# Hybrid transformer layer: MoBA and mLSTM-style attention heads, norms, gated feed-forward block

A Trainium2 kernel in Tile, and a series of changes to it. Each change is traced through the code, then its result is given.

The first phase walks `UNITS`: `load_pair` brings weight blocks into the R ring on sync, `split_unit` makes high and low parts in the W ring, and three-matmul products feed two kinds of attention heads, the gates and the output projection. The second phase, `ffn`, walks `ITEMS`: `gc` groups and `gu` tiles form the gated hidden block from `bq` operands with seven-product schemes, and `ds` items multiply it by the down weights and add into `h1d`, the last one into rows loaded from it. Between the two, `gc_run` transposes its result into `ht`, sixteen transfers regroup it into `fa`, and `gc_hid` splits that into the operands in `hb`. Rings A, A4, R, W and X have fixed slot counts; the framework tracks every read and write of a tile, adds all semaphores, and hands slots of one tag out in code order. `plan` and `at` set priorities, which choose among ready work.

## The inputs

The reference program's inputs, by name, type and shape:

~~~text
x: float32 [1, 512, 1024]
norm_mix_g: float32 [1, 1024]
w_in: float32 [1, 1024, 5640]
conv_w: float32 [1, 4, 1024]
b_igate: float32 [1, 4]
b_fgate: float32 [1, 4]
mlstm_norm_g: float32 [1, 512]
w_proj_a: float32 [1, 512, 1024]
w_proj_b: float32 [1, 512, 1024]
w_out: float32 [1, 1024, 1024]
norm_ffn_g: float32 [1, 1024]
w_gate_up: float32 [1, 1024, 5632]
w_down: float32 [1, 2816, 1024]
norm_final_g: float32 [1024]
~~~

## The kernel

This version passes the check below. Parts that the changes do not touch are left out, as marked.

~~~python
from contextlib import ExitStack
import numpy as np
import concourse.bass as bass
import concourse.tile as tile
from concourse import mybir
from concourse._compat import with_exitstack
F32 = mybir.dt.float32
F32R = mybir.dt.float32r
BF16 = mybir.dt.bfloat16
AF = mybir.ActivationFunctionType
ALU = mybir.AluOpType
AX = mybir.AxisListType.X
P = 128
S = 512
D = 1024
KT = D // P
AH = 8
BH = 4
DFF = 2816
FT = DFF // P
EPS = 1e-6
NEG = -1e30
NEGM = -3e38
SETS = {AF.Exp: 6, AF.Ln: 6, AF.Silu: 18, AF.Sigmoid: 2}
QA, KA, VA, QKB, VB, OB, IB, FB, GA, GB = 0, 512, 1024, 1536, 2560, 3072, 3584, 3588, 3592, 4616
G1, G2, G3, CV, MG, GBIAS = 0, 8, 16, 24, 56, 60
NV = 61
NWARM = 9
C_ID, C_TRI, C_HM, C_MM = 0, 128, 256, 260
NC_ = C_MM + 128
RS = [slice(0, 512), slice(512, 896), slice(896, 1280), slice(1280, 1792)]
RW = 1792
KR = [(0, slice(0, 512)), (1, slice(0, 384)), (2, slice(0, 256)), (2, slice(256, 384))]
WO = (0, 4, 1, 5, 2, 6, 3, 7)
FEAT = np.array([256 * a + 32 * WO.index(m) + j for m in range(KT) for a in range(4) for j in range(32)])
def _unit_order():
    u = []
    u += [("q", 0), ("q", 1), ("k", 0), ("k", 1), ("q", 2), ("q", 3)]
    u += [("va", 0), ("va", 1), ("va", 2), ("va", 3), ("k", 2), ("k", 3)]
    u += [("ob", 0), ("ob", 1)]
    u += [("vb", i) for i in range(4)]
    for h in (0, 2):
        u += [("qkb", h), ("qkb", 4 + h), ("qkb", h + 1), ("qkb", 5 + h)]
    u += [("ob", 2), ("ob", 3)]
    u += [("ga", m) for m in range(8)]
    u += [("gb", m) for m in range(8)]
    u += [("p", m) for m in range(8)]
    u += [("wo", m) for m in WO]
    return u
UNITS = _unit_order()
NGEN = len(UNITS)
NG = 5
H_OFF, L_OFF, S_OFF, U_OFF, E_OFF, O_OFF, D_OFF, S4_OFF, R_OFF, RD_OFF = 1800, 800, 3800, 0, 3000, 1500, 1500, 10000, 1440, 1360
GH, GL, GS, BLD, HLD = 5000, 4000, 6500, 16000, 16000
GLD = {"S1": ("W11", 22000), "S3": ("W11", 21000), "W11": ("W11", 14000), "W12": ("W12", 14000), "W22": ("W22", 16000)}
PRE = 120
ITEMS = [("gc", 0)]
for _j in range(1, NG):
    ITEMS += [("gc", _j), ("ds", _j - 1)]
ITEMS += [("gu", _j) for _j in range(4 * NG, FT)] + [("ds", NG - 1)]
@with_exitstack
def hybrid_layer_kernel(ctx: ExitStack, tc, xT, wall, wgc, wgu, wds, wdl, g3v, vecs, wgates, consts, rope, out):
    nc = tc.nc
    V, A, T = nc.vector, nc.scalar, nc.tensor
    NA, NA4, NR, NW = 33, 9, 8, 10
    NX = 2
    cst = ctx.enter_context(tc.tile_pool(name="cst", bufs=1))
    act = ctx.enter_context(tc.tile_pool(name="act", bufs=NA))
    sm = ctx.enter_context(tc.tile_pool(name="sm", bufs=6))
    psum = ctx.enter_context(tc.tile_pool(name="ps", bufs=2, space=bass.MemoryType.PSUM))
    dram = ctx.enter_context(tc.tile_pool(name="dr", bufs=1, space=bass.MemoryType.DRAM))
    cnt = [0]
    def nm(p="t"):
        cnt[0] += 1
        return f"{p}{cnt[0]}"
    def slot(dt=F32, name="a"):
        return act.tile([P, S], dt, name=nm(name), tag="A")
    def slot4(dt=F32, name="f"):
        return act.tile([P, 4, S], dt, name=nm(name), tag="A4", bufs=NA4)
    def blk(dt=F32, name="b", raw=False):
        t = dict(tag="R", bufs=NR) if raw else dict(tag="W", bufs=NW)
        return act.tile([P, 2 * S], dt, name=nm(name), **t)
    def blk2(dt=F32, name="b", raw=False):
        return blk(dt, name, raw).rearrange("p (x c) -> p x c", x=2)
    def mmb():
        return psum.tile([P, S], F32, name=nm("mm"), tag="mm", bufs=3)
    def sb():
        return psum.tile([P, S], F32, name=nm("s"), tag="S", bufs=3)
    def accb():
        return psum.tile([P, S], F32, name=nm("acc"), tag="acc", bufs=2)
    def small(shape, name="sm", dt=F32):
        return sm.tile(shape, dt, name=nm(name), tag="sm%d" % shape[-1])
    f = lambda t: t.bitcast(F32)
    ph = {"set": None, "load": None, "ins": [], "manual": True}
    raw_ins = lambda i: getattr(i, "ins", i)
    def table(set_id):
        if ph["set"] == set_id:
            return
        with ExitStack() as es:
            for i in ph["ins"]:
                es.enter_context(tc.issue_after(i))
            ld = A.add_instruction(
                mybir.InstLoadActFuncSet(name=nc.get_next_instruction_name(), act_func_set_id=set_id)
            )
        ph.update(set=set_id, load=raw_ins(ld), ins=[])
    def act_(out_, in_, func, **kw):
        if func not in SETS:
            return A.activation(out_, in_, func, **kw)
        table(SETS[func])
        if ph["manual"]:
            return A.activation(out_, in_, func, **kw)
        with tc.issue_after(ph["load"]):
            i = A.activation(out_, in_, func, **kw)
        ph["ins"].append(raw_ins(i))
        return i
    def split_hl(src, name="h", dst=None):
        h, l = dst or (slot(F32R, name + "h"), slot(F32R, name + "l"))
        act_(h, src, AF.Copy)
        V.tensor_tensor(l, src, f(h), op=ALU.subtract)
        return h, l
    quads = {}
    def pair4(key, i):
        if i % 2 == 0:
            quads[key] = slot4(F32R, key)
        o = 2 * (i % 2)
        return quads[key][:, o, :], quads[key][:, o + 1, :]
# ... lines 127 to 129 left out
    NU = len(UNITS)
    LOOK = 2
    def load_pair():
        p = wstate["pair"]
        if p * 2 >= NU:
            return
        for u in (2 * p, 2 * p + 1):
            raw[u] = blk(name="raw", raw=True)
            nc.sync.dma_start(raw[u], wall[u])
        wstate["pair"] += 1
    def split_unit():
        u = wstate["split"]
        wstate["split"] += 1
        whl[u] = split_hl(raw.pop(u), dst=(blk(F32R, "wh"), blk(F32R, "wl")))
        if u % 2 == 1:
            load_pair() if u < NGEN - 4 else st["load"](1)
    def mm3(ps, wh, wl, wk, rh, rl, start, stop):
        n = len(wk)
        for j, k in enumerate(wk):
            c = slice(k * P, (k + 1) * P)
            T.matmul(ps, wh[:, c], rh[j], start=start and j == 0, stop=False)
            T.matmul(ps, wl[:, c], rh[j], start=False, stop=False)
            T.matmul(ps, wh[:, c], rl[j], start=False, stop=stop and j == n - 1)
    man = ExitStack()
    man.enter_context(tc.manual_schedule())
    warm = cst.tile([P, 1], F32, name="warm")
# ... lines 156 to 158 left out
    zero = cst.tile([P, S], BF16, name="zero")
# ... lines 160 to 163 left out
    vec = cst.tile([P, NV], F32, name="vec")
    nc.scalar.dma_start(vec, vecs)
    t0 = [slot4(name="raw0") for _ in range(2)]
    xs = [slot(name="x") for _ in range(KT)]
    for k in range(KT):
        for j in (0, 2) if k == 0 else (0,):
            c = slice(j * P, (j + 2) * P if k == 0 else S)
            nc.sync.dma_start(t0[k // 4][:, k % 4, c], wall[k // 2, :, (k % 2) * S : (k % 2 + 1) * S][:, c])
            if j == 0:
                nc.sync.dma_start(xs[k], xT[k])
    wstate["pair"] = 2
    wstate["split"] = 4
    load_pair()
    con = cst.tile([P, NC_], F32, name="con")
    nc.sync.dma_start(con, consts)
    gw = slot(name="gw").rearrange("p (k c) -> p k c", c=64)
    nc.sync.dma_start(gw, wgates)
    cosr, sinr = slot(name="cos"), slot(name="sin")
    nc.sync.dma_start(cosr, rope[0])
    nc.sync.dma_start(sinr, rope[1])
    col = lambda i: vec[:, i : i + 1]
    ident = con[:, C_ID : C_ID + P]
    ones = cst.tile([P, P], F32, name="ones")
    V.memset(ones, 1.0)
    epsc = cst.tile([P, 1], F32, name="epsc")
    V.memset(epsc, EPS)
    onesr = cst.tile([P, P], F32R, name="onesr")
# ... lines 191 to 195 left out
    def add_sq(key, src, k):
        if k == 0:
            ssum[key] = slot(name="sq")
            act_(ssum[key], src, AF.Square)
            return
        s = slot(name="sq")
        act_(s, src, AF.Square)
        V.tensor_tensor(ssum[key], ssum[key], s, op=ALU.add)
    gws = []
    def split_gw():
        for j in range(2):
            t = slot(F32R, "gws").rearrange("p (k x c) -> p k x c", k=4, x=2)
            split_hl(gw[:, 4 * j : 4 * j + 4, :], dst=(t[:, :, 0, :], t[:, :, 1, :]))
            gws.extend(t[:, k] for k in range(4))
    w0h, w0l = ([slot4(F32R, "w0") for _ in range(2)] for _ in range(2))
    ps0 = [mmb(), mmb(), accb(), accb()]
    for k in range(KT):
# ... lines 213 to 245 left out
    mask2 = cst.tile([P, 2 * P], F32, name="mask2")
# ... lines 247 to 249 left out
    def newton(r, v, new):
        t = new()
        V.tensor_tensor(t, r, r, op=ALU.mult)
        V.scalar_tensor_tensor(t, t, -0.5, v, op0=ALU.mult, op1=ALU.mult)
        V.scalar_tensor_tensor(t, t, 1.5, r, op0=ALU.add, op1=ALU.mult)
        return t
    def columns(row, dst, n=1):
        d = dram.tile([n, S], F32, name=nm("row"))
        nc.gpsimd.dma_start(d, row)
        for h in range(n):
            nc.gpsimd.dma_start(dst[:, :, h], d[h].rearrange("(j p) -> p j", p=P))
    def rstd_rows(ssq, ones, c=slice(0, S)):
        n = c.stop - c.start
        ps = sb()
        for j, q in enumerate(ssq):
            T.matmul(ps[:, :n], ones, q[:, c], start=j == 0, stop=j == len(ssq) - 1)
        v, r = slot(name="v")[:, :n], slot(name="r")[:, :n]
        act_(r, ps[:, :n], AF.Ln, scale=1.0 / D, bias=epsc)
        V.tensor_scalar(v, ps[:, :n], 1.0 / D, EPS, op0=ALU.mult, op1=ALU.add)
        act_(r, r, AF.Exp, scale=-0.5)
        return newton(r, v, lambda: slot(name="rn")[:, :n])
    bulk = []
    def advance(n=1):
        for _ in range(n):
            while bulk:
                try:
                    next(bulk[0])
                    break
                except StopIteration:
                    bulk.pop(0)
    def drain(g=None):
        while bulk and (g is None or g in bulk):
            advance()
    def add(g):
        bulk.append(g)
        return g
    def fill(n=1, mid=None):
        for _ in range(n):
# ... lines 288 to 295 left out
            kind, i = UNITS[u]
            g = run[kind](i, *whl.pop(u))
            next(g, None)
            if mid:
# ... lines 300 to 304 left out
    def proj(wh, wl):
        ps = mmb()
        mm3(ps, wh, wl, range(8), uh, ul, True, True)
        return ps
    st = {}
    def run_qk(kind):
        def fn(i, wh, wl):
            ps = proj(wh, wl)
            yield
            z = slot(name="z")
            act_(z, ps, AF.Copy)
            zqk[(kind, i)] = z
        return fn
# ... lines 318 to 322 left out
    def rope_group(kind, g):
# ... lines 324 to 334 left out
        sd = dram.tile([4, P, S], F32, name=nm("sd"))
# ... lines 336 to 359 left out
    def gate_group(g):
# ... lines 361 to 368 left out
        vb = cst.tile([P, 2, 4], F32, name=nm("vb"))
# ... lines 370 to 376 left out
        def products(ps, t, units):
            c = slice(t * P, (t + 1) * P)
            for j, (wh, wl) in units:
                for e in range(2):
                    k = 2 * j + e
                    h, l = wh[:, S * e : S * e + S], wl[:, S * e : S * e + S]
                    T.matmul(ps, uh[k][:, c], h, start=k == 0, stop=False)
                    T.matmul(ps, uh[k][:, c], l, start=False, stop=False)
                    T.matmul(ps, ul[k][:, c], h, start=False, stop=k == KT - 1)
# ... lines 386 to 422 left out
    def flush():
        for _ in range(len(pend)):
            pend.pop(0)()
    conv = {}
    qkm = {}
    def run_qkb(i, wh, wl):
        ps = proj(wh, wl)
        yield
        z = slot(name="zc")
        V.tensor_tensor(z, ps, rb, op=ALU.mult)
        add(conv_taps(i, z))
    def conv_taps(i, z):
        a = slot(name="cv")
        w = lambda j: col(CV + 4 * i + j)
        V.tensor_scalar(a, z, w(3), None, op0=ALU.mult)
        for s_ in (1, 2, 3):
            V.scalar_tensor_tensor(
                a[:, s_:], z[:, : S - s_], w(3 - s_), a[:, s_:], op0=ALU.mult, op1=ALU.add
            )
        conv[i] = a
        yield
    run["qkb"] = run_qkb
    def silu_batch(idx):
        for i in idx:
            a = conv[i]
            act_(a, a, AF.Silu)
        table(SETS[AF.Exp])
        for i in idx:
            if i < 4:
                st["qk", i] = slot4(F32R, "qk")
            t, o = st["qk", i % 4], 2 * (i // 4)
            qkm[i] = split_hl(conv.pop(i), dst=(t[:, o, :], t[:, o + 1, :]))
            yield
    gz = {}
    def run_g(kind):
        def fn(i, wh, wl):
            ps = proj(wh, wl)
            yield
            z = slot(name=kind)
            if kind == "ob" and i >= 2:
                act_(z, ps, AF.Copy)
            else:
                V.tensor_tensor(z, ps, rb, op=ALU.mult)
            gz[(kind, i)] = z
        return fn
# ... lines 468 to 470 left out
    def run_p(m, wh, wl):
# ... lines 472 to 476 left out
        yield
        ga, gb = gz.pop(("ga", m)), gz.pop(("gb", m))
        act_(ga, ga, AF.Sigmoid)
        act_(gb, gb, AF.Sigmoid)
# ... lines 481 to 486 left out
    h1d = dram.tile([4, P, D], F32, name="h1d")
    ng2 = cst.tile([P, KT], F32, name="ng2")
    def load_xr():
        m = WO[len(xr)]
        t = act.tile([P, S], F32, name=nm("xr"), tag="X", bufs=NX)
        nc.sync.dma_start(t, xT[m])
        xr.append(t)
    bq = {}
    ut = {}
    HS = S // 2
    def bop(o, k):
        if o < 6:
            t = bq[(o // 2, k // 2)].rearrange("p x c -> p (x c)")
            b = 1024 * (k % 2) + HS * (o % 2)
            return t[:, b : b + HS], t[:, b + 512 : b + 512 + HS]
        t = bq[(3, 0)][:, k, :]
        return t[:, 0:HS], t[:, HS:S]
    def bpair(q, k):
        if (q, k // 2) not in bq:
            bq[(q, k // 2)] = slot4(F32R, "bq")
        t = bq[(q, k // 2)]
        return t[:, 2 * (k % 2), :], t[:, 2 * (k % 2) + 1, :]
    trq = []
    def residual():
        while trq:
            n, h = trq.pop(0)
            if n % 4 == 0:
                st["ht"] = slot4(name="ht").rearrange("p j (b e) -> p j b e", e=P)
            o = st["ht"].rearrange("p j b (n e) -> p (j b) n e", e=32)
            V.transpose(o[:, :, n % 4, :], h.rearrange("p (b e) -> p b e", e=32))
            if n % 4 == 3:
                c = 32 * (n - 3)
                for a in range(4):
                    nc.gpsimd.dma_start(
                        h1d[:, :, 256 * a + c : 256 * a + c + P].rearrange("t (b i) c -> i t b c", i=32),
                        st["ht"][32 * a : 32 * a + 32],
                    )
    def run_wo(i, wh, wl):
# ... lines 525 to 543 left out
        else:
            k = m - 4
            u = ut.pop(k)
            v = slot(name="v1")
            V.tensor_scalar(v[:, 0:HS], a, g, None, op0=ALU.mult)
# ... lines 549 to 555 left out
            if k == 0:
                bq[(3, 0)] = slot4(F32R, "bq")
            split_hl(u[:, 0:HS], dst=bop(6, k))
        add_sq(2, h, WO.index(m))
    run["wo"] = run_wo
    sw = {}
    def wpair():
        return blk2(F32R, "w"), blk2(F32R, "w")
    def gu_load(i):
        i -= 4 * NG
        w11 = slot(name="w11")
        nc.sync.dma_start(w11, wgu[i][:, 1024:1536])
        s13 = blk2(name="s13", raw=True)
        nc.sync.dma_start(s13, wgu[i][:, None, 0:512].to_broadcast([P, 2, 512]))
        nc.gpsimd.dma_start(s13, wgu[i][:, 512:1536].rearrange("p (x c) -> p x c", x=2), accum_op=ALU.add)
        r = blk2(name="raw", raw=True)
        nc.sync.dma_start(r, wgu[i].rearrange("p (x c) -> p x c", x=4)[:, 1:4:2])
        sw["gu", 4 * NG + i] = {"w11": w11, "r": r, "s13": s13}
    def gc_load(c, w):
        g = sw.setdefault(("gc", c), {})
        x, add_ = {"W11": (2, None), "S1": (0, 1), "W12": (3, None), "S3": (0, 2), "W22": (1, None)}[w]
        g["raw", w] = [blk(name="raw", raw=True) for _ in range(2)]
        for j, t in enumerate(g["raw", w]):
            nc.sync.dma_start(t, wgc[c, x][:, j * D : j * D + D])
        for j, t in enumerate(g["raw", w]):
            if add_:
                nc.gpsimd.dma_start(t, wgc[c, add_][:, j * D : j * D + D], accum_op=ALU.add)
    clock = {"at": {}, "end": 0}
    def plan():
        t = 0
        LONG = {"W12": 4, "LAST": 1, "W22": 4, "S4": 5}
        seq = [(ITEMS[0], "W11")]
        for j, x in enumerate(ITEMS):
            if j == len(ITEMS) - 1:
                seq += [(x, w) for w in ("S1", "S2", "W12", "S3", "LAST", "W22", "S4")]
                continue
            y = ITEMS[j + 1]
            seq += [(x, w) for w in (("S2", "S1") if x[0] == "gu" else ("S1", "S2")) + ("W12", "S3")]
            if x[0] == "gu" or y[0] == "gu":
                seq += [(y, "W11"), (x, "S4"), (x, "W22")]
            else:
                seq += [(x, "S4"), (x, "W22"), (y, "W11")]
        for x, w in seq:
            clock["at"][x, w] = t
            if x == ITEMS[-1]:
                t += 1360 * LONG.get(w, 2)
            else:
                t += {"gc": 5440, "gu": 1440, "ds": 2720}[x[0]]
        clock["end"] = t
    def at(key, w, off=0):
        t = clock["at"][key, w] + off
        tc.cur_priority = clock["base"] + (t if t > 0 else t // PRE)
    def gu_prep(i):
# ... lines 609 to 611 left out
        def hl(w, src, dst):
            at(key, w, -H_OFF)
            act_(dst[0], src, AF.Copy)
            at(key, w, -L_OFF)
            V.tensor_tensor(dst[1], src, f(dst[0]), op=ALU.subtract)
            return dst
        g["W11"] = hl("W11", w11, (slot(F32R, "w11h"), slot(F32R, "w11l")))
        h, l = hl("S1", s13, wpair())
        g["S1"], g["S3"] = (h[:, 0, :], l[:, 0, :]), (h[:, 1, :], l[:, 1, :])
        at(key, "S2", -S_OFF)
        V.tensor_tensor(s13[:, 0, :], s13[:, 0, :], w11, op=ALU.add)
        V.tensor_tensor(s13[:, 1, :], s13[:, 0, :], r[:, 1], op=ALU.add)
        h, l = hl("S2", s13, wpair())
        g["S2"], g["S4"] = (h[:, 0, :], l[:, 0, :]), (h[:, 1, :], l[:, 1, :])
        h, l = hl("W12", r, wpair())
        g["W22"], g["W12"] = (h[:, 0, :], l[:, 0, :]), (h[:, 1, :], l[:, 1, :])
    GC_W = ("W11", "S1", "S2", "W12", "S3", "S4", "W22")
    def gc_prep(c):
# ... lines 630 to 632 left out
        for w in GC_W:
            src = raw_({"S2": "S1", "S4": "S1"}.get(w, w))
            g[w] = []
            for j, t in enumerate(src):
                h, l = blk(F32R, "w"), blk(F32R, "w")
                at(key, w, 2720 * j - GH)
                act_(h, t, AF.Copy)
                at(key, w, 2720 * j - GL)
                V.tensor_tensor(l, t, f(h), op=ALU.subtract)
                g[w].append((h, l))
            for n, a in (("S1", "W11"), ("S2", "W12")):
                if w != ("S1" if n == "S1" else "W12"):
                    continue
                for j in range(2):
                    at(key, "S2" if n == "S1" else "S3", 2720 * j - GS)
                    V.tensor_tensor(raw_("S1")[j], raw_("S1")[j], raw_(a)[j], op=ALU.add)
    def gc_run(c):
        key = ("gc", c)
        g = sw.pop(key)
        two = range(2)
        def product(ps, w, o, first=False):
# ... lines 654 to 664 left out
        def done(w, t):
            at(key, w, 4080 + 1360 * t)
        def copies(ps, w, name):
            r = []
            for t in two:
                done(w, t)
                r.append(slot(name=name))
                act_(r[t], ps[t], AF.Copy)
            return r
        X = [mmb() for _ in two]
        product(X, "W11", 0, first=True)
        a = copies(X, "W11", "ga")
        Z = [sb() for _ in two]
        product(Z, "S1", 1, first=True)
        x3 = copies(Z, "S1", "gx")
        product(X, "S2", 4)
        b = copies(X, "S2", "gb")
        if c == 0:
            second_norm(key)
        rg = st["rg"]
        Y = [accb() for _ in two]
        product(Y, "W12", 2, first=True)
        for t in two:
            done("W12", t)
            V.tensor_tensor(a[t], Y[t], a[t], op=ALU.subtract)
        product(X, "S3", 5)
        for t in two:
            done("S3", t)
            V.tensor_tensor(x3[t], X[t], x3[t], op=ALU.add)
            act_(x3[t], x3[t], AF.Silu, scale=rg[:, t + 2 : t + 3])
        ht = slot4(name="ht").rearrange("p j (b h e x) -> p (j b) h e x", h=2, e=32, x=2)
        def turn(t, u, s):
            V.tensor_tensor(u, u, s, op=ALU.mult)
            V.transpose(ht[:, :, t // 2, :, t % 2], u.rearrange("p (b e) -> p b e", e=32))
        product(Z, "S4", 3)
        for t in two:
            done("S4", t)
            V.tensor_tensor(b[t], Z[t], b[t], op=ALU.add)
            at(key, "W22", 1360 * t)
            turn(t + 2, b[t], x3[t])
        product(X, "W22", 6)
        for t in two:
            done("W22", t)
            s = slot(name="gs")
            act_(s, X[t], AF.Silu, scale=rg[:, t : t + 1])
            turn(t, a[t], s)
        at(key, "W22", 5440 + 3000)
        fa = hid_t[c] = slot4(name="fa")
        for i in range(4):
            for j in range(4):
                nc.gpsimd.dma_start(
                    fa[32 * j : 32 * j + 32, i, :], ht[32 * i : 32 * i + 32, 4 * j : 4 * j + 4].rearrange("p b h e x -> p (b h e x)")
                )
    hid_t = {}
    def gc_hid(c):
        fa = hid_t.pop(c).rearrange("p a (F e) -> p F a e", F=4)
        v = lambda t: t.rearrange("p (a e) -> p a e", a=4)
        qs = slot(name="hq")
        for i in range(2):
            at(("ds", c), "W11", 8000 * i - HLD)
            e, o = fa[:, 2 * i], fa[:, 2 * i + 1]
            (eA, eB), (oA, oB) = ((x[:, :, 0:64], x[:, :, 64:128]) for x in (e, o))
            q_ = qs[:, HS * i : HS * i + HS]
            t = slot(name="hs")
            lo, hi = v(t[:, A_]), v(t[:, B_])
            V.tensor_tensor(hi, oB, eB, op=ALU.subtract)
            V.tensor_tensor(eB, eA, eB, op=ALU.add)
            V.tensor_tensor(lo, eB, oB, op=ALU.subtract)
            V.tensor_tensor(v(q_), oA, lo, op=ALU.subtract)
            p0, p1 = ((slot(F32R, "ac"), slot(F32R, "ac")) for _ in range(2))
            for n, c_ in enumerate((A_, B_)):
                x, (h, l) = (eA, eB)[n], (v(y[:, c_]) for y in p0)
                act_(h, x, AF.Copy, scale=-1.0)
                V.scalar_tensor_tensor(l, x, -1.0, f(h), op0=ALU.mult, op1=ALU.subtract)
                split_hl((oA, oB)[n], dst=tuple(v(y[:, c_]) for y in p1))
            p2 = split_hl(t, "ac")
            q = slot(F32R, "ac")
            split_hl(q_, dst=(q[:, A_], q[:, B_]))
            ops = [(p[0][:, c_], p[1][:, c_]) for p in (p0, p1, p2) for c_ in (A_, B_)]
            hb[c].append(ops + [(q[:, A_], q[:, B_])])
    def second_norm(key):
        at(key, "S2")
        hl = split_hl(ssum[2], "sq")
        at(key, "W12", -1)
        rb2 = st["rb2"] = rstd_rows(hl, onesr)
        rc, nrc = st["rc"], st["nrc"] = [cst.tile([P, 4], F32, name=n_) for n_ in ("rc2", "nrc2")]
        columns(rb2[0:1, :], rc.rearrange("p (j h) -> p j h", h=1))
        V.tensor_scalar(nrc, rc, -1.0, None, op0=ALU.mult)
        rg = st["rg"] = cst.tile([P, 4], F32, name="rg2")
        d = dram.tile([1, S], F32, name=nm("row"))
        nc.gpsimd.dma_start(d, rb2[0:1, :])
        nc.gpsimd.dma_start(rg.rearrange("p (h x) -> p h x", x=2), d[0].rearrange("(h p x) -> p h x", h=2, x=2))
        residual()
    def ds_load(n):
        g = sw["ds", n] = {"w": {}}
        for j, k in enumerate(("W11", "W21", "W22", "W12")):
            g[k] = blk(name="raw", raw=True)
            nc.sync.dma_start(g[k], wds[n, j])
        if n == NG - 1:
            for k in range(LK):
                raw["dl", k] = blk(name="raw", raw=True)
                nc.sync.dma_start(raw["dl", k], wdl[k])
    DS_W = ("W11", "S1", "S2", "W12", "S3", "S4", "W22")
    def ds_prep(n):
        key = ("ds", n)
        g = sw[key]
        w = g["w"]
        for k in DS_W if n < NG - 1 else DS_W[:3] + (0, 1) + DS_W[3:5] + DS_W[:4:-1]:
# ... lines 773 to 775 left out
            if k[0] == "S":
                a, b = {"S1": ("W21", "W22"), "S2": ("S1", "W11"), "S3": ("W11", "W21"), "S4": ("S2", "W12")}[k]
                at(key, k, -S_OFF if k != "S4" or n < NG - 1 else -S4_OFF)
                g[k] = blk(name="sw")
                V.tensor_tensor(g[k], g[a], g[b], op=ALU.add)
# ... lines 781 to 785 left out
    def prod(ps, w, o, first=False):
        wh, wl = w
        for k in range(4):
            c = slice(k * P, (k + 1) * P)
            bh, bl = bop(o, k)
            T.matmul(ps, wh[:, c], bh, start=first and k == 0, stop=False, skip_group_check=not first)
            T.matmul(ps, wl[:, c], bh, start=False, stop=False, skip_group_check=not first)
            T.matmul(ps, wh[:, c], bl, start=False, stop=k == 3, skip_group_check=not first)
    A_, B_ = slice(0, HS), slice(HS, S)
    def gu_first(i):
        key = ("gu", i)
        g = sw[key]
        at(key, "W11")
        g["X"] = mmb()[:, 0:HS]
        prod(g["X"], g["W11"], 0, first=True)
        at(key, "W11", R_OFF)
        g["s"] = slot(name="s12")
        act_(g["s"][:, A_], g["X"], AF.Copy)
    def gu_main(i):
# ... lines 805 to 810 left out
        act_(s12[:, B_], x, AF.Copy)
        at(key, "S1")
        z = g["Z"] = sb()[:, 0:HS]
        prod(z, g["S1"], 1, first=True)
        at(key, "S1", R_OFF)
        gt = g["t"] = slot(name="gt")
        act_(gt[:, B_], z, AF.Copy)
        at(key, "W12")
        y = accb()[:, 0:HS]
        prod(y, g["W12"], 2, first=True)
        at(key, "W22", U_OFF)
        u = g["u"] = slot(name="up")
        V.tensor_tensor(u[:, A_], y, s12[:, A_], op=ALU.subtract)
        at(key, "S3")
        prod(x, g["S3"], 5)
        at(key, "S3", R_OFF)
        V.tensor_tensor(gt[:, B_], x, gt[:, B_], op=ALU.add)
    hb = [[] for _ in range(NG)]
    hid = []
    def gu_last(i):
        key = ("gu", i)
        g = sw.pop(key)
        x, z, t, u, s12 = g["X"], g["Z"], g["t"], g["u"], g["s"]
        rb2 = st["rb2"]
# ... lines 835 to 852 left out
    def ds_prod(ps, w, n, o, t, first=False):
        wh, wl = w
        c = slice(t * P, (t + 1) * P)
        for k in range(2):
            bh, bl = (x[:, c] for x in hb[n][k][o])
            d = slice(k * S, (k + 1) * S)
            T.matmul(ps, bh, wh[:, d], start=first and k == 0, stop=False, skip_group_check=not first)
            T.matmul(ps, bh, wl[:, d], start=False, stop=False, skip_group_check=not first)
            T.matmul(ps, bl, wh[:, d], start=False, stop=k == 1, skip_group_check=not first)
    LK = FT - 4 * NG
    DL = []
    def dl_prep(k):
        at(ITEMS[-1], "W12", -H_OFF)
        DL.append(split_hl(raw.pop(("dl", k)), dst=(blk(F32R, "w"), blk(F32R, "w"))))
    def ds_run(n):
        key = ("ds", n)
        w = sw.pop(key)["w"]
        r, nr = ([st[x][:, t : t + 1] for t in range(4)] for x in ("rc", "nrc"))
        Lo, Hi = slice(0, S), slice(S, D)
        to = lambda t, c, s: nc.gpsimd.dma_start(h1d[t][:, c], s, accum_op=ALU.add)
        two = range(2)
        X = [mmb() for t in two]
        s1, s2, x3 = [], [], []
        for t in two:
            at(key, "W11", 1360 * t)
            ds_prod(X[t], w["W11"], n, 0, t, first=True)
            at(key, "W11", 1360 * t + RD_OFF)
            s1.append(slot(name="s1"))
            act_(s1[t], X[t], AF.Copy, scale=r[t])
        Z = [sb() for t in two]
        for t in two:
            at(key, "S1", 1360 * t)
            ds_prod(Z[t], w["S1"], n, 1, t, first=True)
            at(key, "S1", 1360 * t + RD_OFF)
            x3.append(slot(name="x3"))
            act_(x3[t], Z[t], AF.Copy, scale=r[t + 2])
# ... lines 889 to 894 left out
        for t in two:
            at(key, "W12", 1360 * t)
            y = accb()
            ds_prod(y, w["W12"], n, 2, t, first=True)
            at(key, "W12", 1360 * t + D_OFF)
            V.scalar_tensor_tensor(s1[t], y, r[t], s1[t], op0=ALU.mult, op1=ALU.subtract)
            to(t, Lo, s1[t])
        for t in two:
            at(key, "S3", 1360 * t)
            ds_prod(X[t], w["S3"], n, 5, t)
            at(key, "S3", 1360 * t + D_OFF)
            V.scalar_tensor_tensor(x3[t], X[t], r[t + 2], x3[t], op0=ALU.mult, op1=ALU.add)
            to(t + 2, Hi, x3[t])
# ... lines 908 to 921 left out
    def ds_end():
        n = NG - 1
        key = ("ds", n)
        w = sw.pop(key)["w"]
        r, nr = ([st[x][:, t : t + 1] for t in range(4)] for x in ("rc", "nrc"))
        two = range(2)
        g3, hs = st["h"]
        ss = {}
        U = 1360
        v_ = lambda: small([P, 1], "v1")
        def add_(t, j, ps, c, d=slice(0, S)):
            h = hs[t][j][:, d]
            return V.scalar_tensor_tensor(h, ps[:, d], c, h, op0=ALU.mult, op1=ALU.add)
        def square(t, j, d=slice(0, S)):
            s = v_()
            act_(slot(name="sq")[:, d], hs[t][j][:, d], AF.Square, scale=D**-0.5, accum_out=s)
            ss.setdefault(t, []).append(s)
        def rstd(t, w_, o):
            at(key, w_, o - 600)
            *s, e = ss[t]
            z, v, q = v_(), v_(), v_()
            i = V.tensor_scalar(z, s[0], s[-1] if len(s) > 1 else 0.0, EPS, op0=ALU.add, op1=ALU.add)
            at(key, w_, o)
            act_(q, e, AF.Ln, bias=z)
            V.tensor_tensor(v, e, z, op=ALU.add)
            return q, v, (i, act_(q, q, AF.Exp, scale=-0.5))
        def apply(t, q, j):
            V.scalar_tensor_tensor(hs[t][j], hs[t][j], q, g3[j], op0=ALU.mult, op1=ALU.mult)
            act_(hs[t][1 - j], hs[t][1 - j], AF.Copy, scale=q)
            for e in (j, 1 - j):
                (nc.scalar if t == 3 and e != j else nc.sync).dma_start(out[t][:, e * S : e * S + S], hs[t][e])
        def times_g(t, j):
            V.tensor_tensor(hs[t][j], hs[t][j], g3[j], op=ALU.mult)
        def last(ps, t, j, first=False, d=slice(0, S)):
            q, c = slice(t * P, (t + 1) * P), slice(j * S + d.start, j * S + d.stop)
            for k in range(LK):
                (ah, al), (wh, wl) = hid[k], DL[k]
                g = dict(skip_group_check=not first)
                T.matmul(ps[:, d], ah[:, q], wh[:, c], start=first and k == 0, stop=False, **g)
                T.matmul(ps[:, d], ah[:, q], wl[:, c], start=False, stop=False, **g)
                T.matmul(ps[:, d], al[:, q], wh[:, c], start=False, stop=k == LK - 1, **g)
        qs = []
        X, Z = [mmb() for t in two], [sb() for t in two]
        for t in two:
            at(key, "W11", U * t)
            ds_prod(X[t], w["W11"], n, 0, t, first=True)
            at(key, "S2", U * t)
            add_(t, 0, X[t], nr[t])
        for t in two:
            at(key, "S1", U * t)
            ds_prod(Z[t], w["S1"], n, 1, t, first=True)
        for t in two:
            at(key, "S2", U * t)
            ds_prod(X[t], w["S2"], n, 4, t)
            at(key, "W12", U * t)
            add_(t + 2, 0, X[t], nr[t + 2])
        for t in two:
            at(key, "W12", 2 * U * t)
            y = accb()
            last(y, t, 0, first=True)
            ds_prod(y, w["W12"], n, 2, t)
            at(key, "W12", 2 * U * (t + 1) + D_OFF)
            add_(t, 0, y, r[t])
            square(t, 0)
        for t in two:
            at(key, "S3", U * t)
            ds_prod(X[t], w["S3"], n, 5, t)
            at(key, "S3", U * t + D_OFF)
            add_(t + 2, 1, X[t], r[t + 2])
        for t in two:
# ... lines 992 to 1023 left out
        with tc.issue_after(raw_ins(i[1])):
            apply(1, qs[1], 1)
        y = accb()
        lo, hi = slice(0, HS), slice(HS, S)
        at(key, "S4", 2 * U)
        last(y, 3, 1, first=True, d=lo)
        at(key, "S4", 3 * U)
        add_(3, 1, y, nr[3], lo)
        square(3, 1, lo)
        at(key, "S4", 5 * U // 2)
        ds_prod(Z[1], w["S4"], n, 3, 1)
        last(Z[1], 3, 0)
        at(key, "S4", 9 * U // 2 + 200)
        add_(3, 0, Z[1], nr[3])
        square(3, 0)
        at(key, "S4", 9 * U // 2)
        last(y, 3, 1, first=True, d=hi)
        at(key, "S4", 5 * U + 200)
        i = add_(3, 1, y, nr[3], hi)
        square(3, 1, hi)
        with tc.issue_after(raw_ins(i)):
            apply(2, qs[2], 0)
        q, v, i = rstd(3, "S4", 5 * U + 800)
        with tc.issue_after(raw_ins(i[0])):
            times_g(3, 0)
        apply(3, newton(q, v, v_), 1)
    def end_load():
        g3 = [act.tile([P, S], F32, name=nm("g3"), tag="X", bufs=NX) for _ in range(2)]
        hs = [[slot(name="h1") for _ in range(2)] for _ in range(4)]
        for j in range(2):
            nc.sync.dma_start(g3[j], g3v[j * S : (j + 1) * S].partition_broadcast(P))
        for t in range(4):
            for j in range(2):
                nc.sync.dma_start(hs[t][j], h1d[t][:, j * S : (j + 1) * S])
        st["h"] = g3, hs
    def ffn():
        plan()
        prep = {"gc": gc_prep, "gu": gu_prep, "ds": ds_prep}
        steps = []
        for kind, n in ITEMS:
            steps += [(kind, n, w) for w in ("W11", "S1", "W12", "S3", "W22")] if kind == "gc" else [(kind, n, None)]
        def load(n, timed=False):
            for _ in range(n):
                kind, i, w = steps.pop(0)
                if timed:
                    at((kind, i), GLD[w][0] if w else "W11", -(GLD[w][1] if w else BLD))
                if w:
                    gc_load(i, w)
                else:
                    {"ds": ds_load, "gu": gu_load}[kind](i)
        def upto(t):
            while steps and ITEMS.index(steps[0][:2]) <= t:
                load(1, True)
        def prepare(t):
            if t < len(ITEMS):
                kind, n = ITEMS[t]
                if kind == "ds":
                    gc_hid(n)
                prep[kind](n)
        st["load"] = load
        while pos[0] < NGEN - 1:
            fill(1)
        c = tc.cur_priority
        clock["base"] = c + 60
        upto(1)
        prepare(0)
        tc.cur_priority = c
        fill(1)
        for t, (kind, n) in enumerate(ITEMS):
            upto(t + 2)
            prepare(t + 1)
            if kind == "gc":
                gc_run(n)
            elif t == len(ITEMS) - 1:
                ds_end()
            elif kind == "ds":
                ds_run(n)
                if ITEMS[t + 1][0] == "gu":
                    gu_first(ITEMS[t + 1][1])
            else:
                gu_main(n)
                if n == FT - 2:
                    end_load()
                if ITEMS[t + 1][0] == "gu":
                    gu_first(ITEMS[t + 1][1])
                gu_last(n)
    rb = rstd_rows([ssum[1]], ones)
    V.tensor_tensor(cosr, cosr, rb, op=ALU.mult)
    V.tensor_tensor(sinr, sinr, rb, op=ALU.mult)
    pg = sb()
    for k in range(KT):
# ... lines 1115 to 1117 left out
    rt = cst.tile([P, 4], F32, name="rt")
# ... lines 1119 to 1136 left out
    scr = dram.tile([BH, RW], F32, name="scr")
    cS = cst.tile([P, 16], F32, name="cS")
    def gates():
# ... lines 1140 to 1163 left out
        for b in range(4):
            nc.gpsimd.dma_start(scr[:, RS[b]], rr[b])
        columns(cr, cS.rearrange("p (j h) -> p j h", h=4), BH)
    fill(1)
# ... lines 1168 to 1175 left out
    def moba_a(h, b):
        qs, k1, k2 = stacks[("qs", h)], stacks[("ks1", h)], stacks[("ks2", h)]
        sums = small([P, 2], "su")
        if b == 0:
            ps = sb()
            cols = (slice(0, P), slice(P, 3 * P))
            for t in range(2):
# ... lines 1183 to 1185 left out
                T.matmul(o, qs[:, t * P : (t + 1) * P], k2[:, 0:n], start=False, stop=True)
            nmx = small([P, 2], "nm")
            ms = act.tile([P, S], F32, name=nm("ms"), tag="X", bufs=NX)
            for t in range(2):
# ... lines 1190 to 1197 left out
            def second():
                r = small([P, 2], "rc")
                V.reciprocal(r, sums)
                for t in range(2):
                    act_(pr[:, cols[t]], pr[:, cols[t]], AF.Copy, scale=r[:, t : t + 1])
# ... lines 1203 to 1205 left out
        ms = act.tile([P, S], F32, name=nm("ms"), tag="X", bufs=NX)
# ... lines 1207 to 1231 left out
        def second():
            V.tensor_tensor(sums, s4[:, 0, :], s4[:, 1, :], op=ALU.add)
            r = small([P, 2], "rc")
            V.reciprocal(r, sums)
            for t in range(2):
                c = slice(0, (3 + t) * P)
                act_(prs[t][:, c], prs[t][:, c], AF.Copy, scale=r[:, t : t + 1])
# ... lines 1239 to 1255 left out
    def moba_c(h, b, pts):
# ... lines 1257 to 1268 left out
        if b == 1:
            if e == 0:
                ya[pair] = slot(name="ya")
            o = acc.pop(h)
            t = slot(name="yl")[0:64, :]
            act_(t, o[64:128, :], AF.Copy)
            V.tensor_tensor(ya[pair][64 * e : 64 * e + 64, :], o[0:64, :], t, op=ALU.add)
            for key in ("qs", "ks1", "ks2"):
                stacks.pop((key, h))
    yb = [None] * 4
    rbc = {}
    wready = set()
    sc_b = 128.0 ** -0.5
    def ml_load(h):
        t = slot4(name="R").rearrange("p b t -> p (b t)")[:, 0:RW]
        nc.gpsimd.dma_start(t, scr[h : h + 1, :].partition_broadcast(P))
        rbc[h] = [t[:, c] for c in RS]
    def ml_w(h):
# ... lines 1287 to 1341 left out
    def ml_d1(h):
        num, den = acc.pop(("n", h)), acc.pop(("d", h))
        sqn, d2, nsb = slot(name="sqn"), slot(name="d2"), slot(name="nsb")
        act_(sqn, num, AF.Square)
        act_(d2, den, AF.Square)
        V.tensor_copy(nsb, num)
        V.tensor_tensor(d2, d2, rbc[h][3], op=ALU.max)
        return split_hl(sqn, "sq"), d2, nsb
# ... lines 1350 to 1361 left out
    def ml_e(h, t):
        ob = gz.pop(("ob", h))
        if h >= 2:
            V.tensor_tensor(ob, ob, rb, op=ALU.mult)
        act_(ob, ob, AF.Sigmoid)
        V.scalar_tensor_tensor(t, t, col(MG + h), ob, op0=ALU.mult, op1=ALU.mult)
        yb[h] = split_hl(t, dst=pair4("yb", h))
# ... lines 1369 to 1376 left out
    def norm_d2(h, a1):
        norms_out[h] = ml_d2(h, *a1)
        yield
    LA, LC = 3, 1
# ... lines 1381 to 1398 left out
        def mid():
            if n == 5:
                gate_group(1)
            for g in todo.pop(n, ()):
                add(g)
            advance(2 if n < 13 else 3)
            second()
# ... lines 1406 to 1436 left out
def _tiles(w):
    K, M = w.shape
    return np.ascontiguousarray(
        w.reshape(K // P, P, M // P, P).transpose(2, 1, 0, 3).reshape(M // P, P, (K // P) * P)
    )
def _ktiles(w):
    return np.ascontiguousarray(w.reshape(4, 2, P, 512).transpose(0, 2, 1, 3).reshape(4, P, 1024))
def _pack(inp):
# ... lines 1445 to 1497 left out
    rope = np.stack([np.tile(np.cos(ang), (4, 1)), np.tile(np.sin(ang), (4, 1))]).astype(np.float32)
    return {"xT": xT, "wall": wall, "wgc": wgc, "wgu": wgu, "wds": wds, "wdl": wdl, "g3v": np.ascontiguousarray(inp["norm_final_g"]), "vecs": vec, "wgates": wg, "consts": con, "rope": rope}
_INS = ["xT", "wall", "wgc", "wgu", "wds", "wdl", "g3v", "vecs", "wgates", "consts", "rope"]
def kernel(**inputs):
# ... lines 1502 to 1506 left out
    for name in _INS:
        a = np.ascontiguousarray(packed[name])
        arrays[f"in_{name}_dram"] = a
        args.append(nc.dram_tensor(f"in_{name}_dram", a.shape, mybir.dt.from_np(a.dtype), kind="ExternalInput").ap())
    args.append(nc.dram_tensor("out_0_dram", (4, P, D), F32, kind="ExternalOutput").ap())
# ... lines 1512 to 1517 left out
~~~

## The check

Each version is built for the chip and then run in the instruction-level simulator with its race detector on. The run must end, and the outputs must be finite and agree with the reference within bounds. A version can fail by a data race (a PSUM bank conflict among them), a semaphore race, a deadlock, NaN or inf, wrong values, a read of memory that it has not written, or a refusal by the build. The simulator fills memory that was never written with NaN and refuses most reads of bytes that still belong to an earlier tile. Tile gives a tile its slot at its first write; tiles of one tag take their slots in the order in which the code first writes them, while other ready work may be reordered; a deadlock over slots is found when the kernel is built.

## Change 1, to the kernel above

~~~diff
--- before.py
+++ after.py
@@ -709,15 +709,17 @@
             act_(s, X[t], AF.Silu, scale=rg[:, t : t + 1])
             turn(t, a[t], s)
         at(key, "W22", 5440 + 3000)
-        fa = hid_t[c] = slot4(name="fa")
+        d = hid_t[c] = dram.tile([P, 4, S], F32, name=nm("ad"))
         for i in range(4):
-            for j in range(4):
-                nc.gpsimd.dma_start(
-                    fa[32 * j : 32 * j + 32, i, :], ht[32 * i : 32 * i + 32, 4 * j : 4 * j + 4].rearrange("p b h e x -> p (b h e x)")
-                )
+            nc.gpsimd.dma_start(
+                d[:, i].rearrange("(g o) x -> o g x", o=32), ht[32 * i : 32 * i + 32].rearrange("p (g b) h e x -> p g (b h e x)", g=4)
+            )
     hid_t = {}
     def gc_hid(c):
-        fa = hid_t.pop(c).rearrange("p a (F e) -> p F a e", F=4)
+        fa = slot4(name="fa")
+        at(("ds", c), "W11", -HLD - 6000)
+        nc.sync.dma_start(fa, hid_t.pop(c))
+        fa = fa.rearrange("p a (F e) -> p F a e", F=4)
         v = lambda t: t.rearrange("p (a e) -> p a e", a=4)
         qs = slot(name="hq")
         for i in range(2):
~~~

The change routes the hidden block from `ht` through a DRAM tile `d`, written by four gpsimd transfers and read back into `fa` by one sync transfer in `gc_hid`. Two things are to be checked: whether the views of `d` and `ht` put every element where the direct copies did, and whether the sync load of `fa` waits for all four writes without blocking loads they need.

`ht` holds 16 blocks of 128 floats per partition, so `4 * j : 4 * j + 4` is one row of 512, and the direct copy put row j of partition 32i+o at `fa[32j+o, i]`. The new source view with `g=4` is [32, 4, 512], with partitions in its first dim only, as the Trainium skill's page "DMA: Bandwidth & Descriptors" demands. In `"(g o) x -> o g x"` element (o, g, x) of `d[:, i]` is row 32g+o. So row g of partition 32i+o lands at `d[32g+o, i]`: the same place. Four writes of 256 KiB fill the 1 MiB of `d`.

The `fa` load reads all of `d` and so depends on all four writes. They need `ht`, built in `gc_run(c)` from weights whose loads are coded earlier, and no later load.

Seven `bq` tiles leave two of nine A4 slots. `gc_hid(c)` stands before `gc_run(c+1)`, so `ht` and `fa` alternate, and for c ≥ 1 each waits at most for a tile two places earlier: `ht` freed by the writes, `fa` by `gc_hid`. Every wait points backwards.

Verdict: it passes the check.

Result: the version passed the check.

## Change 2, to the kernel above

This one passes the check and is taken as given; some later changes start from it.

~~~diff
--- before.py
+++ after.py
@@ -51,8 +51,7 @@
 NGEN = len(UNITS)
 NG = 5
 H_OFF, L_OFF, S_OFF, U_OFF, E_OFF, O_OFF, D_OFF, S4_OFF, R_OFF, RD_OFF = 1800, 800, 3800, 0, 3000, 1500, 1500, 10000, 1440, 1360
-GH, GL, GS, BLD, HLD = 5000, 4000, 6500, 16000, 16000
-GLD = {"S1": ("W11", 22000), "S3": ("W11", 21000), "W11": ("W11", 14000), "W12": ("W12", 14000), "W22": ("W22", 16000)}
+GH, GL, GS, GLD, BLD, HLD = 5000, 4000, 6500, 16000, 16000, 16000
 PRE = 120
 ITEMS = [("gc", 0)]
 for _j in range(1, NG):
@@ -62,7 +61,7 @@
 def hybrid_layer_kernel(ctx: ExitStack, tc, xT, wall, wgc, wgu, wds, wdl, g3v, vecs, wgates, consts, rope, out):
     nc = tc.nc
     V, A, T = nc.vector, nc.scalar, nc.tensor
-    NA, NA4, NR, NW = 33, 9, 8, 10
+    NA, NA4, NR, NW = 32, 9, 8, 10
     NX = 2
     cst = ctx.enter_context(tc.tile_pool(name="cst", bufs=1))
     act = ctx.enter_context(tc.tile_pool(name="act", bufs=NA))
@@ -712,7 +711,7 @@
         fa = hid_t[c] = slot4(name="fa")
         for i in range(4):
             for j in range(4):
-                nc.gpsimd.dma_start(
+                (nc.gpsimd if i % 2 else nc.sync).dma_start(
                     fa[32 * j : 32 * j + 32, i, :], ht[32 * i : 32 * i + 32, 4 * j : 4 * j + 4].rearrange("p b h e x -> p (b h e x)")
                 )
     hid_t = {}
@@ -1066,7 +1065,7 @@
             for _ in range(n):
                 kind, i, w = steps.pop(0)
                 if timed:
-                    at((kind, i), GLD[w][0] if w else "W11", -(GLD[w][1] if w else BLD))
+                    at((kind, i), w or "W11", -(GLD if w else BLD))
                 if w:
                     gc_load(i, w)
                 else:
~~~

## Change 3, on top of change 1

This one passes the check and is taken as given; a later change starts from it.

~~~diff
--- before.py
+++ after.py
@@ -62,7 +62,7 @@
 def hybrid_layer_kernel(ctx: ExitStack, tc, xT, wall, wgc, wgu, wds, wdl, g3v, vecs, wgates, consts, rope, out):
     nc = tc.nc
     V, A, T = nc.vector, nc.scalar, nc.tensor
-    NA, NA4, NR, NW = 33, 9, 8, 10
+    NA, NA4, NR, NW = 33, 8, 10, 10
     NX = 2
     cst = ctx.enter_context(tc.tile_pool(name="cst", bufs=1))
     act = ctx.enter_context(tc.tile_pool(name="act", bufs=NA))
@@ -711,7 +711,7 @@
         at(key, "W22", 5440 + 3000)
         d = hid_t[c] = dram.tile([P, 4, S], F32, name=nm("ad"))
         for i in range(4):
-            nc.gpsimd.dma_start(
+            nc.sync.dma_start(
                 d[:, i].rearrange("(g o) x -> o g x", o=32), ht[32 * i : 32 * i + 32].rearrange("p (g b) h e x -> p g (b h e x)", g=4)
             )
     hid_t = {}
~~~

## Change 4, on top of change 2

~~~diff
--- before.py
+++ after.py
@@ -61,7 +61,7 @@
 def hybrid_layer_kernel(ctx: ExitStack, tc, xT, wall, wgc, wgu, wds, wdl, g3v, vecs, wgates, consts, rope, out):
     nc = tc.nc
     V, A, T = nc.vector, nc.scalar, nc.tensor
-    NA, NA4, NR, NW = 32, 9, 8, 10
+    NA, NA4, NR, NW = 33, 9, 8, 10
     NX = 2
     cst = ctx.enter_context(tc.tile_pool(name="cst", bufs=1))
     act = ctx.enter_context(tc.tile_pool(name="act", bufs=NA))
@@ -711,7 +711,7 @@
         fa = hid_t[c] = slot4(name="fa")
         for i in range(4):
             for j in range(4):
-                (nc.gpsimd if i % 2 else nc.sync).dma_start(
+                nc.gpsimd.dma_start(
                     fa[32 * j : 32 * j + 32, i, :], ht[32 * i : 32 * i + 32, 4 * j : 4 * j + 4].rearrange("p b h e x -> p (b h e x)")
                 )
     hid_t = {}
~~~

The change restores the A ring to 33 slots and puts all sixteen `fa` transfers back on gpsimd, keeping the single `GLD` lead. Two things are to be checked: whether the gpsimd queue can order `fa` transfers, weight accumulations and `h1d` accumulations without a circular wait, and whether the single lead keeps R first writes in an order that lets every slot be released.

The first `fa` transfers carry priority 32640 + 8440 = 41080. They need `ht` and one A4 slot: seven `bq` tiles, `ht` and `fa` make nine, and `NA4` is 9. The first entries on gpsimd that need this `fa` are the next group's transfers, at 70720 + 8440 = 79160, the `to` additions of `("ds", 0)`, from 84320 + 1500, and the `S1` additions of `("gc", 2)`, at 100640 − 16000 = 84640, whose R slots `("ds", 0)` may free. All come later, and `fa` needs none of them. For its data, an accumulation into a weight block waits only for its own sync load. The queue has no backward wait that closes.

R first writes follow `steps`, which lists `W11`, `S1`, `W12`, `S3`, `W22`; the lead sets only priorities. The two `W11` blocks end with the addition into `S1`, after splits that take 8 of 10 W slots. The two `S1` blocks then stay through `W12` and `S3`, at most six blocks that must be together, under eight. A `ds` item holds four, the last one six. Every release depends on the same or an earlier item. The A ring only gains a slot.

Verdict: it passes the check.

Result: the version passed the check.

## Change 5, on top of change 2

~~~diff
--- before.py
+++ after.py
@@ -61,7 +61,7 @@
 def hybrid_layer_kernel(ctx: ExitStack, tc, xT, wall, wgc, wgu, wds, wdl, g3v, vecs, wgates, consts, rope, out):
     nc = tc.nc
     V, A, T = nc.vector, nc.scalar, nc.tensor
-    NA, NA4, NR, NW = 32, 9, 8, 10
+    NA, NA4, NR, NW = 34, 8, 9, 10
     NX = 2
     cst = ctx.enter_context(tc.tile_pool(name="cst", bufs=1))
     act = ctx.enter_context(tc.tile_pool(name="act", bufs=NA))
~~~

The change sets the A ring to 34 slots, the A4 ring to 8 and the R ring to 9, keeping the direct `ht` to `fa` transfers. Two things are to be checked: whether eight A4 slots hold the `bq` tiles together with an `ht` and the `fa` it fills, and whether nine R slots serve the paired raw blocks in their order of first writes.

`bpair` makes one A4 tile for each `(q, k // 2)`: three `q` by two halves is six, and `bq[(3, 0)]` is the seventh. `gc_run` uses operands 0 to 6 for every `c`, and `gu_first` and `gu_main` read some of them again through `bop`. After `gc_run(0)` come `gc_run(1)` to `gc_run(4)` and two `gu` items, so none of the seven is released yet.

`gc_run(0)` gives `ht` its slot at the first `V.transpose` in `turn`: 7 + 1 = 8, and `NA4` is now 8. `fa` takes its slot at its first write, one of the sixteen transfers, and finds none free. `ht` is released only when all sixteen transfers have read it, and that blocked transfer is one of them. `fa` waits for `ht`, and `ht` waits for `fa`; the `bq` tiles cannot help, since they wait for `gc_run(1)` onwards.

The nine R slots are more than before and start no circle. Yet without `fa`, `gc_hid(0)` cannot write its A tiles, the copies of `gc_run(1)` wait behind them for theirs, its `S2` products stall, and W and R fill behind them.

Verdict: it deadlocks.

Result: the version deadlocked.

~~~text
DeadlockException: Deadlock detected!
Tile fa865_4185 (needed by I-4190, InstDMACopy from kernel.py::714) is waiting for a slot of tag 'A4' of pool 'act' (bufs=8); all of that tag's slots are held by bq710_3441, bq720_3487, bq722_3493, bq723_3497, bq745_3637, bq755_3686, bq757_3692, ht862_4122.
Tile w836_3933 (needed by I-3935, InstActivation from kernel.py::107) is waiting for a slot of tag 'W' of pool 'act' (bufs=10); all of that tag's slots are held by w822_3903, w823_3904, w824_3907, w825_3908, w830_3921, w831_3922, w832_3925, w833_3926, w834_3929, w835_3930.
Tile raw868_4206 (needed by I-4208, InstDMACopy from kernel.py::578) is waiting for a slot of tag 'R' of pool 'act' (bufs=9); all of that tag's slots are held by raw771_3755, raw776_3770, raw777_3771, raw810_3877, raw811_3879, raw812_3881, raw813_3883, raw866_4202, raw867_4203.
[cut]
~~~

## Change 6, on top of change 3

~~~diff
--- before.py
+++ after.py
@@ -62,7 +62,7 @@
 def hybrid_layer_kernel(ctx: ExitStack, tc, xT, wall, wgc, wgu, wds, wdl, g3v, vecs, wgates, consts, rope, out):
     nc = tc.nc
     V, A, T = nc.vector, nc.scalar, nc.tensor
-    NA, NA4, NR, NW = 33, 8, 10, 10
+    NA, NA4, NR, NW = 34, 8, 9, 10
     NX = 2
     cst = ctx.enter_context(tc.tile_pool(name="cst", bufs=1))
     act = ctx.enter_context(tc.tile_pool(name="act", bufs=NA))
~~~

The change moves the A ring from 33 to 34 slots and the R ring from 10 to 9, leaving the sync writes of `d` as they are. Two things are to be checked: whether nine R slots let `gc_load` and `ds_load` proceed in order of first writes, and whether a sync load waiting for an R slot never holds back a `d` write or `fa` load which that slot's release needs.

`gc_load` writes two R blocks for each of five names. The `W11` pair ends with its addition into `S1`; the `S1` pair, updated in place, stays through `W12` and `S3` until the `S4` split: at most six blocks that must be together. `ds_load` writes four, and six in the last item with the two `dl` blocks. Six is under nine. `split_unit` loads a new pair only after it has split an odd unit, and the kernel above runs those lines with `NR` 8. In bytes A gains 2 KiB and R gives back 4 KiB per partition.

On sync, the loads of `("gc", 2)` can need R slots that `("ds", 0)` frees, and its products need `hb[0]`, so `fa` and `d`. Their earliest priority is 95200 − 22000 = 73200; the `d` writes stand at 41080 and the `fa` load at 54160. The `d` writes need only `ht` from `gc_run(0)`. With 7 `bq` tiles and `ht` in eight slots, `fa` waits for those same writes to free `ht`. Every wait is on earlier work.

Verdict: it passes the check.

Result: the version passed the check.

## Change 7, to the kernel above

~~~diff
--- before.py
+++ after.py
@@ -62,7 +62,7 @@
 def hybrid_layer_kernel(ctx: ExitStack, tc, xT, wall, wgc, wgu, wds, wdl, g3v, vecs, wgates, consts, rope, out):
     nc = tc.nc
     V, A, T = nc.vector, nc.scalar, nc.tensor
-    NA, NA4, NR, NW = 33, 9, 8, 10
+    NA, NA4, NR, NW = 34, 8, 9, 10
     NX = 2
     cst = ctx.enter_context(tc.tile_pool(name="cst", bufs=1))
     act = ctx.enter_context(tc.tile_pool(name="act", bufs=NA))
@@ -712,7 +712,7 @@
         fa = hid_t[c] = slot4(name="fa")
         for i in range(4):
             for j in range(4):
-                nc.gpsimd.dma_start(
+                (nc.gpsimd if i % 2 else nc.sync).dma_start(
                     fa[32 * j : 32 * j + 32, i, :], ht[32 * i : 32 * i + 32, 4 * j : 4 * j + 4].rearrange("p b h e x -> p (b h e x)")
                 )
     hid_t = {}
~~~

The change sets the A ring to 34 slots, the A4 ring to 8 and the R ring to 9, and alternates the `fa` transfers between sync and gpsimd. Two things are to be checked: whether eight A4 slots hold the live `bq` tiles plus `ht` and `fa` during their transfer, and whether `fa` transfers on sync never wait on work that needs a later sync load.

Six `bq` tiles come from `bpair`, keyed `(q, k // 2)` with q below 3, and `run_wo` adds `bq[(3, 0)]`. All seven are operands of every `gc_run(c)`, since its calls of `product` name operands 0 to 6. When `gc_run(0)` reaches its end, four more such groups are still to come, so seven of the eight A4 slots stay held. The transposes in `turn` put `ht` in the eighth.

The line `fa = hid_t[c] = slot4(name="fa")` takes no slot; the first transfer into `fa` does. That transfer reads `ht`, so `ht` must be live while `fa` is written, and 7 + 1 + 1 = 9 exceeds 8. The circle has two steps: the first transfer waits for a slot, and the only tile that could free one without later groups is `ht`, which is freed after the sixteen transfers.

The queue choice does not enter. Whether the blocked transfer is on sync or on gpsimd, it would want the same slot. `gc_hid(0)` then never gets its input, `gc_run(1)` waits behind it for A tiles, and the weight rings stop too.

Verdict: it deadlocks.

Result: the version deadlocked.

~~~text
DeadlockException: Deadlock detected!
Tile fa865_4185 (needed by I-4190, InstDMACopy from kernel.py::715) is waiting for a slot of tag 'A4' of pool 'act' (bufs=8); all of that tag's slots are held by bq710_3441, bq720_3487, bq722_3493, bq723_3497, bq745_3637, bq755_3686, bq757_3692, ht862_4122.
Tile w836_3933 (needed by I-3935, InstActivation from kernel.py::108) is waiting for a slot of tag 'W' of pool 'act' (bufs=10); all of that tag's slots are held by w822_3903, w823_3904, w824_3907, w825_3908, w830_3921, w831_3922, w832_3925, w833_3926, w834_3929, w835_3930.
Tile raw868_4206 (needed by I-4208, InstDMACopy from kernel.py::579) is waiting for a slot of tag 'R' of pool 'act' (bufs=9); all of that tag's slots are held by raw771_3755, raw776_3770, raw777_3771, raw810_3877, raw811_3879, raw812_3881, raw813_3883, raw866_4202, raw867_4203.
[cut]
~~~

## Change 8, to the kernel above

This one passes the check and is taken as given; later changes start from it.

~~~diff
--- before.py
+++ after.py
@@ -62,7 +62,7 @@
 def hybrid_layer_kernel(ctx: ExitStack, tc, xT, wall, wgc, wgu, wds, wdl, g3v, vecs, wgates, consts, rope, out):
     nc = tc.nc
     V, A, T = nc.vector, nc.scalar, nc.tensor
-    NA, NA4, NR, NW = 33, 9, 8, 10
+    NA, NA4, NR, NW = 32, 9, 8, 10
     NX = 2
     cst = ctx.enter_context(tc.tile_pool(name="cst", bufs=1))
     act = ctx.enter_context(tc.tile_pool(name="act", bufs=NA))
@@ -712,7 +712,7 @@
         fa = hid_t[c] = slot4(name="fa")
         for i in range(4):
             for j in range(4):
-                nc.gpsimd.dma_start(
+                nc.sync.dma_start(
                     fa[32 * j : 32 * j + 32, i, :], ht[32 * i : 32 * i + 32, 4 * j : 4 * j + 4].rearrange("p b h e x -> p (b h e x)")
                 )
     hid_t = {}
~~~

## Change 9, on top of change 8

~~~diff
--- before.py
+++ after.py
@@ -712,7 +712,7 @@
         fa = hid_t[c] = slot4(name="fa")
         for i in range(4):
             for j in range(4):
-                nc.sync.dma_start(
+                nc.scalar.dma_start(
                     fa[32 * j : 32 * j + 32, i, :], ht[32 * i : 32 * i + 32, 4 * j : 4 * j + 4].rearrange("p b h e x -> p (b h e x)")
                 )
     hid_t = {}
~~~

The change moves all sixteen `fa` transfers from the sync queue to the scalar queue. Two things are to be checked: whether the scalar queue never holds an `fa` transfer ahead of an activation that its `ht` input or A4 slot release depends on, and whether `gc_hid` reads `fa` only after all sixteen scalar-issued transfers have landed.

The `fa` transfers are the last lines of `gc_run`, at `W22` + 8440. `ht` comes from `turn`, whose second factors are the four `AF.Silu` results of the same `gc_run`, coded earlier and at most at `W22` + 5440. Seven `bq` tiles, `ht` and `fa` fill the nine A4 slots. For c ≥ 1 the slot for `fa` is freed by `gc_hid(c-1)`, whose activations stand before `gc_run(c)` in the code and at `W22` − 10560 and `W22` − 2560. So each activation that a transfer needs precedes it. Activations that need the transfer belong to `gc_hid(c)`, coded after it.

Each transfer writes `fa[32 * j : 32 * j + 32, i, :]`, 64 KiB; sixteen of them cover the 1 MiB once. `gc_hid` views `fa` as `"p a (F e) -> p F a e"`, so even one block `fa[:, 2 * i]` spans 128 partitions and all four `a`, touching all sixteen. The Trainium skill's page "DMA: Bandwidth & Descriptors" says completion is not FIFO per issuing engine, but every transfer is a tracked writer, and the framework adds the waits. Both tiles are F32, so no cast arises.

Verdict: it passes the check.

Result: the version passed the check.
